# A change to a kernel

A Trainium2 kernel in raw Bass. Each change is traced through the code before it is run; then its result is given, and at the end why.

## The inputs

From the reference program:

~~~python
D_MODEL = 1024
BATCH = 1
SEQ = 2048
DEPTH = 1
DEC_BATCH = 8
DEC_SEQ = 1
PAST_LEN = 512
PAGE_SIZE = 128
D_MIX = D_MODEL
C_CONV = D_MIX // 2
N_HEADS = 8
HEAD_DIM = (D_MIX - C_CONV) // N_HEADS
N_KV_HEADS = 2
GROUP = N_HEADS // N_KV_HEADS
CONV_W = 31
N_IDX_HEADS = 4
IDX_DIM = 64
TOPK_MAX = 256
N_META = 16
NUM_BUCKETS = 32
MAX_DISTANCE = 128
Q_BLOCK = 128
EPS = 1e-6
LN_EPS = 1e-5
PROJ_SIZES = (C_CONV, C_CONV, C_CONV,
              N_HEADS * HEAD_DIM, N_KV_HEADS * HEAD_DIM,
              N_KV_HEADS * HEAD_DIM, N_HEADS * HEAD_DIM,
              N_IDX_HEADS * IDX_DIM, IDX_DIM, N_IDX_HEADS)
PROJ_SPLITS = tuple(int(s) for s in np.cumsum(PROJ_SIZES)[:-1])
D_IN = int(sum(PROJ_SIZES))
kernel_name = "hymba_conformer_dsa_decode_step"
_drawn_inputs = setup_inputs
def setup_inputs(seed: int = 0) -> dict:
    key = jax.random.key(seed)
    ks = jax.random.split(key, 17)
    n_pages = PAST_LEN // PAGE_SIZE
    n_pool = (DEC_BATCH * n_pages * 5) // 4
    nrm = jax.random.normal
    page_table = jax.random.permutation(ks[6], n_pool)[:DEC_BATCH * n_pages].reshape(DEC_BATCH, n_pages).astype(jnp.int32)
    return {
        "x_prompt": nrm(ks[0], (BATCH, SEQ, D_MODEL), jnp.float32),
        "x_sample": nrm(ks[1], (DEC_BATCH, DEC_SEQ, D_MODEL), jnp.float32),
        "cache_k": nrm(ks[2], (DEPTH, n_pool, PAGE_SIZE, N_KV_HEADS, HEAD_DIM), jnp.float32),
        "cache_v": nrm(ks[3], (DEPTH, n_pool, PAGE_SIZE, N_KV_HEADS, HEAD_DIM), jnp.float32),
        "cache_idx_k": nrm(ks[4], (DEPTH, n_pool, PAGE_SIZE, IDX_DIM), jnp.float32),
        "state_conv": 0.5 * nrm(ks[5], (DEPTH, DEC_BATCH, CONV_W - 1, C_CONV), jnp.float32),
        "page_table": page_table,
        "meta_tokens": nrm(ks[7], (N_META, D_MODEL), jnp.float32),
        "rel_bias": 0.5 * nrm(ks[8], (NUM_BUCKETS, N_HEADS), jnp.float32),
        "norm_g": 1.0 + 0.05 * nrm(ks[9], (DEPTH, D_MODEL), jnp.float32),
        "w_in": nrm(ks[10], (DEPTH, D_MODEL, D_IN), jnp.float32) * D_MODEL ** -0.5,
        "conv_w": nrm(ks[11], (DEPTH, CONV_W, C_CONV), jnp.float32) * CONV_W ** -0.5,
        "conv_b": 0.02 * nrm(ks[12], (DEPTH, C_CONV), jnp.float32),
        "conv_ln_g": 1.0 + 0.05 * nrm(ks[13], (DEPTH, C_CONV), jnp.float32),
        "conv_ln_b": 0.02 * nrm(ks[14], (DEPTH, C_CONV), jnp.float32),
        "w_out": nrm(ks[15], (DEPTH, D_MIX, D_MODEL), jnp.float32) * D_MIX ** -0.5,
        "final_norm_g": 1.0 + 0.05 * nrm(ks[16], (D_MODEL,), jnp.float32),
    }
def setup_inputs(seed=0):
    import zlib
    import numpy as np
    out = dict(_drawn_inputs(seed))
    spreads = {}
    factors = {'rel_bias': 3.731, 'conv_b': 5.936, 'conv_ln_g': 3.434, 'conv_ln_b': 8.0}
    for name, (base, spread) in spreads.items():
        noise = np.random.default_rng([zlib.crc32(name.encode()), seed]).standard_normal(out[name].shape)
        drawn = base * np.exp(spread * noise) if base else spread * noise
        out[name] = __import__('jax').numpy.asarray(drawn.astype(out[name].dtype))
    for name, factor in factors.items():
        out[name] = (out[name] * factor).astype(out[name].dtype)
    return out
~~~

## The kernel

This version passes the check below. Parts that the changes do not touch are left out, as marked.

~~~python
import concourse.bass as bass
from concourse import mybir
from contextlib import ExitStack
import math
import numpy as np
f32 = mybir.dt.float32
f32r = mybir.dt.float32r
bf16 = mybir.dt.bfloat16
i32 = mybir.dt.int32
ALU = mybir.AluOpType
ACT = mybir.ActivationFunctionType
AX = mybir.AxisListType
D = 1024
KC = D // 128
SEQ, META = 2048, 16
LP = SEQ + META
P = 128
NT = -(-LP // P)
LAST = NT - 1
LREM = LP - LAST * P
SROW, NS = 32, 8
C = 512
CC = C // 128
NH, HD, NKV, GRP = 8, 64, 2, 4
IH = 4
TAPS = 31
PAST, PAGE = 512, 128
NPAGE = PAST // PAGE
LS = PAST + 1
TOPK_P, TOPK_S = 256, 128
NBUCKET = 32
OFF = dict(ua=0, ub=512, gc=1024, q=1536, k=2048, v=2176, ga=2304, iq=2816, ik=3072, iw=3136)
NAT = 2 * 128 + 64 + IH
NEG = -1.0e30
EPS, LN_EPS = 1e-6, 1e-5
HALF = 8
SLOTS = NT - HALF
HALVES = ([[14, 15, 16], [11, 12, 13], [8, 9, 10]], [[5, 6, 7], [2, 3, 4], [0, 1]])
UNIT = 1024
def width(i):
    return min((i + 1) * P, LP)
def pieces(i):
    return [(a, min(UNIT, width(i) - a)) for a in range(0, width(i), UNIT)]
def t5_bucket(rel):
    n = np.maximum(rel, 0)
    exact = NBUCKET // 2
    large = exact + (np.log(np.maximum(n, 1).astype(np.float32) / np.float32(exact))
                     / np.float32(math.log(128 / exact)) * np.float32(NBUCKET - exact)).astype(np.int32)
    return np.where(n < exact, n, np.minimum(large, NBUCKET - 1))
BANDX = 384
CONST_COLS = dict(ident=(0, 128), causal=(128, 128), e8=(256, 64), e4=(320, 32), iota=(352, 24), kk=(376, NT),
                  ones=(393, 128), e8t=(521, 8), band=(529, BANDX), samp=(529 + BANDX, LS),
                  flip=(529 + BANDX + LS, 128), avg=(529 + BANDX + LS + 128, 128))
NCONST = 529
WIN = 32
WROWS = 2 * WIN
WPT = P // WIN
NWP = WPT * LAST + 1
NW = NWP + NS
CB = 64
NCB = C // CB
USLOT = NT + 1
HROWS = WROWS + WIN
def constants():
    c = np.zeros((128, NCONST + BANDX + LS + 256), np.float32)
    def at(name):
        a, n = CONST_COLS[name]
        return c[:, a:a + n]
# ... lines 69 to 80 left out
    at("iota")[:] = np.tile(np.arange(8), 3)
# ... lines 82 to 88 left out
def part(cst, name):
    a, n = CONST_COLS[name]
    return cst[:, a:a + n]
def tile_rows(i):
    if i == 0:
        return [(0, META, "meta", 0), (META, P - META, "x", 0)]
    if i == LAST:
        return [(0, LREM, "x", LAST * P - META), (SROW, NS, "sample", 0)]
    return [(0, P, "x", i * P - META)]
class Jobs:
    def __init__(self, jobs):
        self.jobs = jobs
    def count(self, n, kinds):
        return sum(1 for j in self.jobs[:n] if j[0] in kinds)
XS = 3
def index_pages(mem):
    return mem.scores[:, 0:NS * NPAGE * 64].rearrange("p (n d) -> p n d", d=64)
def key_pages(mem):
    return mem.uw[:, 0:NS * NPAGE * 128].rearrange("p (n d) -> p n d", d=128)
def load_weights(eng, t, mem, n):
    w3 = t.w_in[0].rearrange("(c p) n -> p c n", p=128)
    cols = chunk_columns(*CHUNKS[n // NCHUNK][n % NCHUNK])
    at = 0
    for a, k in cols:
        eng.dma_start(mem.wst[:, n % 2, :, at:at + k], w3[:, :, a:a + k]).then_inc(mem.w_ld[n % 2], 32 // len(cols))
        at += k
def page_no(eng, ptab, n, cache):
    return eng.value_load(ptab[0:1, n:n + 1], min_val=0, max_val=cache.shape[1] - 1)
def load_known_pages(eng, pages, numbers, cache, dst, pages_in):
    for n in pages:
        eng.dma_start(dst[:, n, :], cache[0, bass.ds(numbers[n], 1)].rearrange("o s n d -> (o s) (n d)")).then_inc(pages_in, 16)
def load_pages(eng, pages, ptab, cache, layout, dst, pages_in):
    for n in pages:
        v = page_no(eng, ptab, n, cache)
        eng.dma_start(dst[:, n, :], cache[0, bass.ds(v, 1)].rearrange(layout)).then_inc(pages_in, 16)
def project_norm_and_keys(nc, t, mem):
# ... lines 125 to 134 left out
    J = Jobs(jobs)
    with ExitStack() as ctx:
        sb = lambda n, s, d=f32: ctx.enter_context(nc.sbuf_tensor(n, s, d))
        sem = lambda n: ctx.enter_context(nc.semaphore(n))
# ... lines 139 to 153 left out
        psum = ctx.enter_context(nc.psum_tensor("psum0", [128, 4, UNIT], f32))
# ... lines 155 to 167 left out
        def x_arrived(eng, i):
            eng.wait_ge(x_in[i % XS], 16 * sum(n_in[i % XS:i + 1:XS]))
        def nat_written(eng, i):
            n = sum(3 * n for n in ([1] * LAST + [2])[i % 2:i + 1:2])
            eng.wait_ge(nat_out[i % 2], 16 * n)
        def slot(i):
            return i if i < HALF else i - HALF
# ... lines 175 to 177 left out
            def load_x(i):
                if i >= XS:
                    sp.wait_ge(xs_done, i - XS + 1)
                if i == LAST:
                    sp.wait_ge(zeroed, 1)
                for p0, n, what, r0 in tile_rows(i):
                    src = {"meta": t.meta_tokens, "x": t.x_prompt[0], "sample": t.x_sample[:, 0, :]}[what]
                    sp.dma_start(xst[p0:p0 + n, i % XS, :], src[r0:r0 + n, :]).then_inc(x_in[i % XS], 16)
            def write_natural(i):
                sp.wait_ge(nat_done, i + 1)
                n = natst[:, i % 2]
                for p0, rows, what in ([(0, P, "p")] if i < LAST else [(0, LREM, "p"), (SROW, NS, "s")]):
                    r = slice(i * P, i * P + rows)
                    ko = t.nk_p[0, 0, r] if what == "p" else t.nk_s[0, :, 0]
                    vo = t.nv_p[0, 0, r] if what == "p" else t.nv_s[0, :, 0]
                    io = t.nik_p[0, 0, r] if what == "p" else t.nik_s[0, :, 0]
                    q = slice(p0, p0 + rows)
                    sp.dma_start(ko.rearrange("t n d -> t (n d)"), n[q, 0:128]).then_inc(nat_out[i % 2], 16)
                    sp.dma_start(vo.rearrange("t n d -> t (n d)"), n[q, 128:256]).then_inc(nat_out[i % 2], 16)
                    sp.dma_start(io, n[q, 256:320]).then_inc(nat_out[i % 2], 16)
# ... lines 198 to 255 left out
            def square(i):
                x_arrived(act, i)
                if i:
                    act.wait_ge(sq_done, i)
                nc.scalar.activation(sq[:, :], xst[:, i % XS, :], ACT.Square, accum_out=ssq[:, i:i + 1]).then_inc(sq_done, 1)
# ... lines 261 to 287 left out
            def scale(i):
                dve.wait_ge(rstd_done, i + 1)
                if i >= 2:
                    dve.wait_ge(pe_job, J.jobs.index(("xT", i - 2)) + 1)
                nc.vector.scalar_tensor_tensor(xs[:, i % 2, :], xst[:, i % XS, :], rstd[:, i:i + 1], gb[:, :], ALU.mult, ALU.mult)\
                  .then_inc(xs_done, 1)
# ... lines 294 to 339 left out
INDEXER = [("iq", 0), ("iq", 1)]
OTHERS = [("q", j) for j in range(4)] + [(a, j) for j in range(4) for a in ("ub", "ua")] + \
        [(a, j) for a in ("gc", "ga") for j in range(4)]
IQ_AT = 3
CHUNKS = (INDEXER + OTHERS, OTHERS[:IQ_AT] + INDEXER + OTHERS[IQ_AT:])
NCHUNK = len(CHUNKS[0])
SCORE_AT = {(0, 0): 0, (0, 13): 1, (1, 6): 2}
GROUPS = [[16, 15, 14], [13, 12, 11, 10], [9, 8, 7, 6, 5, 4, 3, 2]]
GMAX = max(len(g) for g in GROUPS)
SCOLS = max(sum(width(i) for i in g) for g in GROUPS)
score_col = lambda g, k: sum(width(i) for i in GROUPS[g][:k])
selected = lambda g: sum(len(x) for x in GROUPS[:g])
SEARCH = 8
TINY = 2.0 ** -100
GATES = ("gc", "ga")
def chunk_columns(name, j):
    if name in ("q", "ga"):
        return [(OFF[name] + 64 * j, 64), (OFF[name] + 256 + 64 * j, 64)]
    return [(OFF[name] + 128 * j, 128)]
KEYS = [range(a, min(a + UNIT // P, NT)) for a in range(0, NT, UNIT // P)]
KEYS_AT = (1, 15)
ROWS_AT, PAGES_AT = (1, 9), ((1, 17), (1, 18), (1, 20), (1, 21))
def select_jobs():
    jobs, late = [], []
    def put_late():
        jobs.extend(late)
        late.clear()
# ... lines 367 to 393 left out
def project_and_select(nc, t, mem):
# ... lines 395 to 404 left out
    with ExitStack() as ctx:
        sb = lambda n, s, d=f32: ctx.enter_context(nc.sbuf_tensor(n, s, d))
        sem = lambda n: ctx.enter_context(nc.semaphore(n))
# ... lines 408 to 439 left out
        psum = ctx.enter_context(nc.psum_tensor("psum1", [128, 4, UNIT], f32))
# ... lines 441 to 463 left out
        def made(eng, m):
            if staged_jobs[m][1] in GATES:
                eng.wait_ge(staged, m + 1)
            else:
                eng.wait_ge(combined, sum(1 for s in staged_jobs[:m + 1] if s[1] not in GATES))
        ut_out = [sem(f"ut_out{s}") for s in range(2)]
        def slot_written(eng, m):
            eng.wait_ge(out_s[m % 2], 16 * sum(dmas(s[1]) for s in staged_jobs[m % 2:m + 1:2]))
        def slot_free(eng, m):
            _, kind, j, h, b = staged_jobs[m]
            if kind == "ua":
                eng.wait_ge(pe_job, ut_of[h, j, b][1] + 1)
            else:
                slot_written(eng, m)
        def slots(h, b):
            tiles = HALVES[h][b]
            return tiles[0] - (HALF if h == 0 else 0), len(tiles)
        def write_masks(eng, g):
            for k, i in enumerate(GROUPS[g]):
                eng.wait_ge(mask_ready, selected(g) + k + 1)
                eng.dma_start(t.d_mask[i, :, 0:width(i)], scores[:, score_col(g, k):].bitcast(bf16)[:, 0:width(i)])\
                   .then_inc(mask_out[k], 16)
        score_jobs = [n for n, j in enumerate(jobs) if j[0] == "score"]
        score_no = {n: m for m, n in enumerate(score_jobs)}
        act_no = lambda n: n + 1 - sum(1 for s in staged_jobs if s[0] <= n)
        block = ctx.enter_context(nc.Block())
        @block.sync
        def _(sp):
            def load_w(n):
                sp.wait_ge(w_lo, n - 1)
                load_weights(sp, t, mem, n)
# ... lines 495 to 568 left out
            for k in range(GMAX):
                sp.wait_ge(mask_out[k], 16 * sum(1 for g in GROUPS if k < len(g)))
        @block.gpsimd
        def _(pool):
            def low(n):
                pool.wait_ge(w_hi, n + 1)
                nc.gpsimd.tensor_tensor(out=wl[:, n % 2], in0=wst[:, n % 2], in1=wh[:, n % 2].bitcast(f32),
                                        op=ALU.subtract).then_inc(w_lo, 1)
# ... lines 577 to 606 left out
            def high(n):
                act.wait_ge(w_ld[n % 2], 32 * (n // 2 + 1))
                if n >= 2:
                    act.wait_ge(pe_job, lastjob[uses[n - 2]] + 1)
                nc.scalar.activation(wh[:, n % 2], wst[:, n % 2], ACT.Copy).then_inc(w_hi, 1)
# ... lines 612 to 700 left out
            def arrived(n):
                if n in stage_no:
                    pe.wait_ge(staged, stage_no[n] + 1)
                else:
                    pe.wait_ge(act_job, act_no(n))
# ... lines 706 to 779 left out
        def _(dve):
            V = nc.vector
            dr = V.drain
            TT = lambda out, a, b, op: V.tensor_tensor(out=out, in0=a, in1=b, op=op)
# ... lines 784 to 791 left out
            for gno, tiles in enumerate(GROUPS):
                G = len(tiles)
# ... lines 794 to 801 left out
                for c, i in enumerate(tiles):
                    if gno:
                        for k, x in enumerate(GROUPS[gno - 1]):
                            if score_col(gno - 1, k) < score_col(gno, c + 1) and score_col(gno, c) < score_col(gno - 1, k + 1):
                                dve.wait_ge(mask_out[k], 16 * sum(1 for g in GROUPS[:gno] if k < len(g)))
                    for head in range(IH):
                        for a, n in pieces(i):
# ... lines 809 to 851 left out
                def inside():
                    TT(gef[:, :], T[:, 0, :], lo[:, 0, :], ALU.is_le)
                    TT(num[:, :], T[:, 0, :], hi[:, 0, :], ALU.is_ge)
                    TT(jj[:, :], lo[:, 0, :], hi[:, 0, :], ALU.add)
                    dr()
                    TT(fall[:, :], gef[:, :], num[:, :], ALU.max)
                    V.tensor_scalar(jj[:, :], jj[:, :], 0.5, None, ALU.mult)
                    dr()
                    V.copy_predicated(out=T[:, 0, :], mask=fall[:, :], data=jj[:, :])
                    dr()
                def count(at, into):
                    for c, i in enumerate(tiles):
                        V.tensor_scalar(hit[:, 0:width(i)], sc[c], at[:, c:c + 1] if len(at.shape) == 2 else at[:, c], 0.0,
                                        ALU.is_ge, ALU.add, accum_out=into[:, c:c + 1])
                        dr()
                def narrow():
                    count(T[:, 0, :], T[:, 1, :])
                    TT(ge[:, :], T[:, 1, :], kt[:, :], ALU.is_ge)
                    TT(lt[:, :], T[:, 1, :], kt[:, :], ALU.is_lt)
                    dr()
                    V.copy_predicated(out=lo[:, :, :], mask=B3(ge[:, :]), data=T[:, :, :])
                    V.copy_predicated(out=hi[:, :, :], mask=B3(lt[:, :]), data=T[:, :, :])
                    dr()
                inside()
                narrow()
                V.tensor_scalar(gef[:, :], ge[:, :], 8.0, -4.0, ALU.mult, ALU.add)
                TT(num[:, :], T[:, 1, :], k4[:, :], ALU.subtract)
                dr()
                TT(num[:, :], num[:, :], gef[:, :], ALU.add)
                dr()
                TT(num[:, :], num[:, :], slope[:, :], ALU.mult)
                dr()
                TT(T[:, 0, :], T[:, 0, :], num[:, :], ALU.add)
                dr()
                inside()
                narrow()
                def between():
                    TT(gap[:, :, :], lo[:, :, :], hi[:, :, :], ALU.subtract)
                    TT(num[:, :], lo[:, 1, :], k4[:, :], ALU.subtract)
                    dr()
                    V.reciprocal(jj[:, :], gap[:, 1, :])
                    dr()
                    V.scalar_tensor_tensor(num[:, :], num[:, :], 0.75, jj[:, :], ALU.mult, ALU.mult)
                    dr()
                    V.scalar_tensor_tensor(num[:, :], num[:, :], 0.125, gap[:, 0, :], ALU.add, ALU.mult)
                    dr()
                    TT(T[:, 0, :], lo[:, 0, :], num[:, :], ALU.subtract)
                    dr()
                    TT(T[:, 0, :], T[:, 0, :], hi[:, 0, :], ALU.min)
                    dr()
                for op_lo, op_hi, guess in ((ALU.is_le, ALU.is_gt, tiny), (ALU.is_lt, ALU.is_equal, zero)):
                    between()
                    V.tensor_scalar(gef[:, :], lo[:, 0, :], 0.0, None, op_lo)
                    dr()
                    V.scalar_tensor_tensor(upd[:, :], hi[:, 0, :], TINY, gef[:, :], op_hi, ALU.mult)
                    dr()
                    V.copy_predicated(out=T[:, 0, :], mask=upd[:, :], data=guess[:, :])
                    dr()
                    narrow()
                with V.Fori(0, SEARCH - 4):
                    between()
                    narrow()
                def eight_below():
                    for c, i in enumerate(tiles):
                        s = sc[c]
                        V.tensor_scalar(run[:, 0:width(i)], s, hi[:, 0, c:c + 1], NEG, ALU.is_ge, ALU.mult)
                        dr()
                        TT(run[:, 0:width(i)], run[:, 0:width(i)], s, ALU.add)
                        dr()
                        V.max(m8[:, c, :], run[:, 0:width(i)])
                        dr()
                    TT(jj[:, :], kt[:, :], hi[:, 1, :], ALU.subtract)
                    TT(num[:, :], lo[:, 0, :], m8[:, :, 7], ALU.is_ge)
                    dr()
                    V.tensor_scalar(more[:, :], jj[:, :], 8.0, None, ALU.is_gt)
                    dr()
                    TT(more[:, :], more[:, :], num[:, :], ALU.is_gt)
                    dr()
                    V.tensor_reduce(flag[:, 0:1], more[:, :], AX.X, ALU.max)
                    dr()
                    V.transpose(flagT[:, :], flag[:, :])
                    dr()
                    V.tensor_reduce(flagi[:, :], flagT[:, :], AX.X, ALU.max)
                    dr()
                    return sum(V.value_load(flagi[32 * q:32 * q + 1, 0:1], min_val=0, max_val=1) for q in range(4))
                left = V.alloc_register(f"left{gno}")
                V.reg_mov(left, eight_below())
                with V.While(left):
                    V.tensor_copy(T[:, 0, :], m8[:, :, 7])
                    dr()
                    narrow()
                    V.reg_mov(left, eight_below())
                V.tensor_scalar(jc[:, :], jj[:, :], 8.0, -1.0, ALU.min, ALU.add)
                dr()
                TT(hot[:, :, :], iota, B8(jc[:, :]), ALU.is_equal)
                dr()
                TT(hot[:, :, :], hot[:, :, :], m8[:, :, :], ALU.mult)
                dr()
                V.tensor_reduce(T[:, 0, :], hot[:, :, :], AX.X, ALU.add)
                dr()
                TT(hot[:, :, :], m8[:, :, :], B8(T[:, 0, :]), ALU.is_gt)
                dr()
                V.tensor_reduce(above[:, :], hot[:, :, :], AX.X, ALU.add)
                dr()
                TT(tie_room[:, :], jj[:, :], above[:, :], ALU.subtract)
                dr()
                for c, i in enumerate(tiles):
                    w = width(i)
                    s, e, k = sc[c], hit[:, 0:w], run[:, 0:w]
                    V.tensor_scalar(e, s, T[:, 0, c:c + 1], None, ALU.is_equal)
                    dr()
                    V.tensor_tensor_scan(k, e, e, 0.0, ALU.add, ALU.max)
                    dr()
                    V.scalar_tensor_tensor(k, k, tie_room[:, c:c + 1], e, ALU.is_le, ALU.mult)
                    dr()
                    V.scalar_tensor_tensor(scores[:, score_col(gno, c):].bitcast(bf16)[:, 0:w], s, T[:, 0, c:c + 1], k,
                                           ALU.is_gt, ALU.add).then_inc(mask_ready, 1)
                    dr()
TILE_ORDER = [LAST] + list(range(LAST - 1, -1, -1))
NQ, QA = 4, 32
BANKA = 512 // NW
CONV_JOBS = [(q, a, min(BANKA, QA - a)) for q in range(NQ) for a in range(0, QA, BANKA)]
PER_Q = len(CONV_JOBS) // NQ
CONV_STEPS = [(2, 3, 3, 4, 4), (6, 7, 7, 8, 8), (10, 11, 11, 12, 12), (14, 15, 15, 16, 16)]
CONV_STEP = [x for q in CONV_STEPS for x in q]
NORM = [[LAST]] + [[i - 1, i] for i in range(LAST - 1, 0, -2)]
SUM_STEP = [18 + 3 * k for k in range(len(NORM))]
SQ_STEP = [s + 3 for s in SUM_STEP]
TURN_STEP = [s + 5 for s in SUM_STEP]
def attend_and_convolve(nc, t, mem):
    pairs = [(LAST, GRP - 1)] + [(i, j) for i in TILE_ORDER[1:] for j in range(GRP)]
    sides = lambda p: 2 if p else 1
    first_step = lambda n: 1 + GRP * (n - 1) if n else 0
    last_step = lambda n: GRP * n
    sides_before = lambda p: 2 * p - 1 if p else 0
    NP_ = len(pairs)
    ujobs = [("S", 0)]
    LBANK = 512
    first_logits = len(ujobs)
    bank_pieces = lambda i: [(a, min(LBANK, width(i) - a)) for a in range(0, width(i), LBANK)]
    for p, (i, j) in enumerate(pairs):
        ujobs += [("L", p, side, a, k) for side in range(sides(p)) for a, k in bank_pieces(i)]
    u_no = {j: n for n, j in enumerate(ujobs)}
    nblk = lambda i: -(-width(i) // P)
    per = lambda p: 2 if p else 4
    groups = lambda p: [(b, min(per(p), nblk(pairs[p][0]) - b)) for b in range(0, nblk(pairs[p][0]), per(p))]
    ptjobs = [("page", 0), ("page", 1), ("own", 0)] + [("page", b) for b in range(2, NS)] + [("sT", 0), ("sP", 0)]
    for p, (i, j) in enumerate(pairs):
        ptjobs += [("T", p, b, k) for b, k in groups(p)]
        if p and j == GRP - 1:
            ptjobs.append(("R", p))
        ptjobs += [("C", e) for e in range(len(CONV_JOBS)) if CONV_STEP[e] == p]
        ptjobs += [("M", k) for k in range(len(NORM)) if SUM_STEP[k] == p]
        ptjobs += [("V", k) for k in range(len(NORM)) if SQ_STEP[k] == p]
        ptjobs += [("Y", k, i) for k in range(len(NORM)) if TURN_STEP[k] == p for i in NORM[k]]
    pt_no = {j: n for n, j in enumerate(ptjobs)}
    tjobs = [j for j in ptjobs if j[0] == "T"]
    t_no = {j: n for n, j in enumerate(tjobs)}
    pv_after = lambda p: NS + 1 + sum(len(groups(x)) for x in range(p + 1))
    tile_no = {i: n for n, i in enumerate(TILE_ORDER)}
    band0 = lambda i: max(0, (i - 1) * P)
    LW = NT * P
    with ExitStack() as ctx:
        sb = lambda n, s, d=f32: ctx.enter_context(nc.sbuf_tensor(n, s, d))
        sem = lambda n: ctx.enter_context(nc.semaphore(n))
        kh, kl = mem.kh, mem.kl
        vs = sb("vs", [128, NT, 128])
        L = sb("L", [128, 4, LW])
        yc = sb("yc", [128, NW, P])
        early = yc[:, :, :].rearrange("p n c -> p (n c)")
        band = sb("band", [128, NH, 2 * P])
        bm = sb("bm", [128, 2, NH, 2 * P])
        q16 = sb("q16", [128, NKV, P], f32r)
        band16 = sb("band16", [128, P + LREM])
        mask = sb("mask", [128, 2, LP], bf16)
        qt = sb("qt", [128, 2, NH, P], f32r)
        gate = sb("gate", [128, 2, GRP, P])
        pts = sb("pts", [128, 3, 4 * P])
        rb = sb("rb", [128, 2, GRP, P])
        mix = sb("mix", [128, 2, GRP, P])
        es = sb("es", [128, 2, NH])
        ri = sb("ri", [128, 2, NH])
        rx = sb("rx", [128, GRP, 2, HD])
        mx = sb("mx", [128, 4, 8])
        nm = sb("nm", [128, 4])
        bc = early[0:32, 0:LS]
        sS = early[0:NS * NH, LS:2 * LS]
        m16 = early[0:NS, 2 * LS:3 * LS]
        qp = early[:, 3 * LS:3 * LS + NS * NS * NH].rearrange("p (a b) -> p a b", a=NS)
        rel = sb("rel", [32, NH])
        relrep = sb("relrep", [32, NS, NH])
        own = early[0:NS, 3 * LS + NS * NS * NH:3 * LS + NS * NS * NH + 256]
        ownT = sb("ownT", [128, NS])
        flags_at = 3 * LS + NS * NS * NH + 256
        m16b = early[0:NS, flags_at:flags_at + LS // 2 + 1].bitcast(bf16)[:, 0:LS]
        smx, ssum = sb("smx", [NS * NH, 1]), sb("ssum", [NS * NH, 1])
        spick = sb("spick", [NS * NH, NS])
        sown = sb("sown", [NS, NS * NH])
        som = sb("som", [128, GRP, NS])
        uw = mem.uw[:, :].rearrange("p (n c) -> p n c", c=2 * QA)
        ht = sb("ht", [128, WIN, 2 * QA])
        flip = sb("flip", [128, 2, 128])
        cbt = sb("cbt", [128, P])
        spare = uw[:, :, :].rearrange("p a b -> p (a b)")
        cT = spare[:, 0:2 * C].rearrange("p (s g t) -> p s g t", s=2, t=P)
        y2 = spare[:, 2 * C:2 * C + (NS + 1) * P].rearrange("p (n c) -> p n c", c=P)
        s1, s2 = sb("s1", [128, 2, NS + 1]), sb("s2", [128, 2, NS + 1])
        mean, var, rs = sb("mean", [128, 2, NS + 1]), sb("var", [128, 2, NS + 1]), sb("rs", [128, 2, NS + 1])
        ve, mhalf = sb("ve", [128, NS + 1]), sb("mhalf2", [128, NS + 1])
        s1_done, sub_done, y2_done, s2_done, rs_done, turn_zero = [sem(x) for x in
            ("s1_done", "sub_done", "y2_done", "s2_done", "rs_done", "turn_zero")]
        ptab = mem.ptab
        U = ctx.enter_context(nc.psum_tensor("psU", [128, 2, UNIT], f32))
        PT = ctx.enter_context(nc.psum_tensor("psT", [128, 2, 512], f32))
        OT = ctx.enter_context(nc.psum_tensor("psO", [128, 2, 512], f32))
        logits_bank = lambda n: U[:, (n - first_logits) // 2 % 2, (n - first_logits) % 2 * LBANK:][:, 0:LBANK]
        kpage = key_pages(mem)
        vpage = L[:, 2:4, :].rearrange("p a b -> p (a b)")[:, 0:NS * NPAGE * 128].rearrange("p (n d) -> p n d", d=128)
        c_in, band_in, v_in, s_in, pg_in = sem("c_in2"), sem("band_in"), sem("v_in"), sem("s_in"), mem.pg_in
        vp_in = sem("vp_in")
        q_in = [sem(f"q_in{s}") for s in range(2)]
        m_in = [sem(f"m_in{s}") for s in range(2)]
        g_in = [sem(f"g_in{s}") for s in range(2)]
        pe_u, dve_u = sem("pe_u"), sem("dve_u")
        pe_pt, act_pt, pe_pv = sem("pe_pt"), sem("act_pt"), sem("pe_pv")
        nm_ready, exp_done, ri_ready, bm_ready, tile_done = sem("nm_ready"), sem("exp_done"), sem("ri_ready"), sem("bm_ready"), sem("tile_done")
        mix_out = [sem(f"mix_out{s}") for s in range(2)]
        rel_done, m16_done, s_neg, s_exp, s_norm = sem("rel_done"), sem("m16_done"), sem("s_neg"), sem("s_exp"), sem("s_norm")
        vpp_in = sem("vpp_in")
        spick_done, som_done, pad_done, vpad_done = sem("spick_done"), sem("som_done"), sem("pad_done"), sem("vpad_done")
        q16_zero, mix_zero, b16_in = sem("q16_zero"), sem("mix_zero"), sem("b16_in")
        uw_in, ht_in, uw_zero, pstep, fc_in, conv_out = [sem(x) for x in
            ("uw_in", "ht_in", "uw_zero", "pstep", "fc_in", "conv_out")]
        cT_out = [sem(f"cT_out{s}") for s in range(2)]
        yn_done = sem("yn_done")
        last_conv = lambda q: pt_no["C", (q + 1) * PER_Q - 1] + 1
        act_copies = lambda job: 1 + sum(1 for j in ptjobs[:pt_no[job]] if j[0] != "C")
        def norm_windows(k, at):
            if NORM[k][0] == LAST:
                return at[:, NWP - 1:NW]
            return at[:, 0:WPT * LAST].rearrange("p (w i) c -> p w i c", i=LAST)[:, :, NORM[k][0]:NORM[k][1] + 1]
        def norm_flat(k, at):
            return at[:, 0:NS + 1] if NORM[k][0] == LAST else at[:, 0:2 * WPT].rearrange("p (w i) -> p w i", i=2)
        norm_count = lambda k: NS + 1 if NORM[k][0] == LAST else 2 * WPT
        turned = {i: n for n, i in enumerate(i for tiles in NORM for i in tiles)}
        block = ctx.enter_context(nc.Block())
        hp = NS * NPAGE // 2
        masks_loaded = lambda n: 16 * (n // 2 + (1 if n % 2 else NH))
        q_loaded = lambda n: 16 * (n // 2 + (1 if n % 2 else 2))
        def tile_of_step(p):
            return pairs[p][0] if 0 <= p < NP_ and pairs[p][1] == GRP - 1 else None
        @block.sync
        def _(sp):
            sp.dma_start(qp[:, :, :].rearrange("p a b -> p (a b)"), t.d_qs).then_inc(s_in, 16)
            sp.dma_start(own[:, 0:128], t.nk_s[0, :, 0].rearrange("b n d -> b (n d)")).then_inc(s_in, 16)
            sp.dma_start(own[:, 128:256], t.nv_s[0, :, 0].rearrange("b n d -> b (n d)")).then_inc(s_in, 16)
            sp.dma_start(m16b[:, :], t.d_mask[LAST, SROW:SROW + NS, 0:LS]).then_inc(s_in, 16)
            sp.dma_start(bc[:, :], t.consts[0:32, NCONST + BANDX:NCONST + BANDX + LS]).then_inc(c_in, 16)
            sp.dma_start(rel[:, :], t.rel_bias).then_inc(c_in, 16)
            def load_tile(n):
                i = TILE_ORDER[n]
                s = n % 2
                if n >= 2:
                    sp.wait_ge(tile_done, n - 1)
                if n == 0:
                    sp.wait_ge(q16_zero, 1)
                    for side in range(NKV):
                        at = slice(64 * side, 64 * side + 64)
                        sp.dma_start(q16[:, side, at].rearrange("p (h t) -> p h t", t=LREM).bitcast(f32),
                                     t.d_q[i, :, GRP * side:GRP * side + GRP, 0:LREM]).then_inc(q_in[s], 16)
                    for h in range(NH):
                        sp.dma_start(mask[h * LREM:(h + 1) * LREM, s, 0:LP], t.d_mask[i, 0:LREM, 0:LP]).then_inc(m_in[s], 16)
                else:
                    sp.dma_start(qt[:, s].bitcast(f32), t.d_q[i]).then_inc(q_in[s], 16)
                sp.dma_start(gate[:, s], t.d_ga[:, :, i * P:(i + 1) * P].rearrange("c p t -> p c t")).then_inc(g_in[s], 16)
                if n and i >= 2:
                    sp.dma_start(mask[:, s, 0:width(i)], t.d_mask[i, :, 0:width(i)]).then_inc(m_in[s], 16)
            def load_windows(q):
                if q:
                    sp.wait_ge(pe_pt, last_conv(q - 1))
                else:
                    sp.wait_ge(uw_zero, 1)
                    sp.wait_ge(pe_pt, pt_no["page", NS - 1] + 1)
                main = WPT * LAST
                for r in range(2):
                    b = 2 * q + r
                    a0, a1, a2 = CB * r, CB * r + WIN, CB * r + WROWS
                    u = t.d_un[b].rearrange("p s c -> p (s c)")
                    sp.dma_start(ht[a0:a2, :, :].rearrange("p m c -> p (m c)"),
                                 bass.AP(t.d_cw.tensor, b * HROWS * CB, [[CB, WROWS], [1, WIN * CB]])).then_inc(ht_in, 16)
                    sp.dma_start(uw[a1:a2, 0:main, :].rearrange("p (w i) c -> p w (i c)", w=WPT),
                                 u[:, CB:(LAST + 1) * CB].rearrange("(w p) x -> p w x", p=WIN)).then_inc(uw_in, 16)
                    sp.dma_start(uw[a1:a2, main, :], u[0:WIN, NT * CB:USLOT * CB]).then_inc(uw_in, 16)
                    sp.dma_start(uw[a0:a1, LAST:main, :].rearrange("p (w i) c -> p w (i c)", w=WPT - 1),
                                 u[0:P - WIN, CB:(LAST + 1) * CB].rearrange("(w p) x -> p w x", p=WIN)).then_inc(uw_in, 16)
                    sp.dma_start(uw[a0:a1, 0:LAST, :].rearrange("p i c -> p (i c)"), u[P - WIN:P, 0:LAST * CB]).then_inc(uw_in, 16)
                    sp.dma_start(uw[a0:a1, main, :], u[P - WIN:P, LAST * CB:NT * CB]).then_inc(uw_in, 16)
                    sp.dma_start(uw[a0 + 2:a1, NWP:NW, :],
                                 t.state_conv[0, :, :, CB * b:CB * b + CB].rearrange("b k c -> k b c")).then_inc(uw_in, 16)
                    sp.dma_start(uw[a1:a1 + 1, NWP:NW, :], t.d_un[b:b + 1, SROW:SROW + NS, NT, :]).then_inc(uw_in, 16)
            load_tile(0)
            for h in range(NH):
                sp.dma_start(band16[h * LREM:(h + 1) * LREM, :],
                             bass.AP(t.d_r.tensor, P - 1 + h * BANDX, [[NH * BANDX - 1, LREM], [1, P + LREM]])).then_inc(b16_in, 16)
            sp.dma_start(band[:, :, :], bass.AP(t.d_r.tensor, P - 1, [[NH * BANDX - 1, P], [BANDX, NH], [1, 2 * P]])).then_inc(band_in, 16)
            sp.dma_start(vs[:, 0:LAST, :], t.nv_p[0, 0, 0:LAST * P].rearrange("(i p) n d -> p i (n d)", p=P)).then_inc(v_in, 16)
            sp.dma_start(vs[0:LREM, LAST, :], t.nv_p[0, 0, LAST * P:LP].rearrange("p n d -> p (n d)")).then_inc(v_in, 16)
            load_known_pages(sp, range(hp, 2 * hp), mem.numbers, t.cache_v, vpage, vp_in)
            load_tile(1)
            load_windows(0)
            sp.dma_start(flip[:, :, :].rearrange("p a b -> p (a b)"),
                         t.consts[:, NCONST + BANDX + LS:NCONST + BANDX + LS + 256]).then_inc(fc_in, 16)
            for g in range(4):
                sp.dma_start(cbt[WIN * g:WIN * g + WIN, :].rearrange("p (q a) -> p q a", a=QA),
                             t.conv_b[0].rearrange("(q g a) -> g q a", g=4, a=QA)[g:g + 1].to_broadcast([WIN, NQ, QA])).then_inc(fc_in, 16)
            for p in range(NP_ + 3):
                for q in range(NQ - 1):
                    if p == CONV_STEPS[q][-1] + 1:
                        load_windows(q + 1)
                for k, tiles in enumerate(NORM):
                    if p == TURN_STEP[k] + 1:
                        for i in tiles:
                            n = turned[i]
                            sp.wait_ge(act_pt, act_copies(("Y", k, i)))
                            sp.dma_start(t.d_y[:, :, i * P:(i + 1) * P].rearrange("g c t -> c g t"), cT[:, n % 2]).then_inc(cT_out[n % 2], 16)
                if tile_of_step(p - 2) is not None:
                    n = tile_no[tile_of_step(p - 2)]
                    sp.wait_ge(tile_done, n + 1)
                    sp.dma_start(t.d_mix[TILE_ORDER[n]], mix[:, n % 2]).then_inc(mix_out[n % 2], 16)
                    if n + 2 < NT:
                        load_tile(n + 2)
            for s in range(2):
                sp.wait_ge(mix_out[s], 16 * len(TILE_ORDER[s::2]))
                sp.wait_ge(cT_out[s], 16 * len(TILE_ORDER[s::2]))
        @block.gpsimd
        def _(pool):
            G = nc.gpsimd
            G.memset(q16[:, :, :].bitcast(f32), 0.0).then_inc(q16_zero, 1)
            G.memset(uw[:, NWP:NW, :], 0.0).then_inc(uw_zero, 1)
            G.memset(mix[:, 0], 0.0).then_inc(mix_zero, 1)
            load_pages(pool, range(hp), ptab, t.cache_v, "o s n d -> (o s) (n d)", vpage, vpp_in)
            steps = [0]
            def chained(ins):
                steps[0] += 1
                ins.then_inc(pstep, 1)
                pool.wait_ge(pstep, steps[0])
            pool.wait_ge(band_in, 16)
            def band_mask(n):
                i = TILE_ORDER[n]
                s = n % 2
                a, k = band0(i), width(i) - band0(i)
# ... lines 1203 to 1205 left out
                if i >= 2:
                    pool.wait_ge(m_in[s], masks_loaded(n))
                    chained(G.tensor_scalar(mask[:, s, 0:width(i)], mask[:, s, 0:width(i)], -NEG, NEG, ALU.mult, ALU.add))
                else:
# ... lines 1210 to 1217 left out
            def squares(k):
                n = norm_count(k)
                pool.wait_ge(sub_done, k + 1)
                if k == 0:
                    G.memset(cT[:, 0], 0.0).then_inc(turn_zero, 1)
                else:
                    pool.wait_ge(s2_done, k)
                if NORM[k][0] == LAST:
                    to = y2[:, 0:n, :]
                else:
                    to = y2[:, 0:n, :].rearrange("p (w i) c -> p w i c", i=2)
                G.tensor_tensor(out=to, in0=norm_windows(k, yc), in1=norm_windows(k, yc), op=ALU.mult).then_inc(y2_done, 1)
            def inverse_deviation(k):
                n = norm_count(k)
                pool.wait_ge(act_pt, act_copies(("V", k)))
                chained(G.tensor_scalar(ve[:, 0:n], var[:, k % 2, 0:n], 1.0, LN_EPS, ALU.mult, ALU.add))
                G.tensor_tensor(out=rs[:, k % 2, 0:n], in0=ve[:, 0:n], in1=mhalf[:, 0:n], op=ALU.pow).then_inc(rs_done, 1)
# ... lines 1235 to 1246 left out
        def _(act):
            A = nc.scalar
            def evac(job, out, src):
                act.wait_ge(pe_pt, pt_no[job] + 1)
                A.activation(out, src, ACT.Copy).then_inc(act_pt, 1)
            def page_keys(b):
                if b >= 3:
                    act.wait_ge(pe_pv, b - 2)
                evac(("page", b), pts[:, b % 3, :], PT[:, pt_no["page", b] % 2, :])
# ... lines 1256 to 1269 left out
            def exps(p):
                i, j = pairs[p]
                for side in range(sides(p)):
                    act.wait_ge(nm_ready, sides_before(p) + side + 1)
                    b = (2 * p + side) % 4
                    A.activation(L[:, b, 0:width(i)], L[:, b, 0:width(i)], ACT.Exp, bias=nm[:, b:b + 1],
                                 accum_out=es[:, tile_no[i] % 2, j % GRP + 4 * side:j % GRP + 4 * side + 1]).then_inc(exp_done, 1)
# ... lines 1277 to 1316 left out
        def _(dve):
            V = nc.vector
            dr = V.drain
            TT = lambda out, a, b, op: V.tensor_tensor(out=out, in0=a, in1=b, op=op)
# ... lines 1321 to 1332 left out
            def sample_out():
                dve.wait_ge(pe_pv, NS + 1)
                for side in range(2):
                    rows = slice(64 * side, 64 * side + 64)
                    V.tensor_copy(som[rows, :, :], OT[rows, 0, 0:NS * NH].rearrange("p (b g h) -> p g h b", b=NS, g=2)[:, side])
                V.memset(L[:, 2:4, LP:LW], 0.0).then_inc(vpad_done, 1)
                dr().then_inc(som_done, 1)
            def convolved(e, q, a, k):
                c, pt = slice(q * QA + a, q * QA + a + k), PT[:, pt_no["C", e] % 2]
                if e == 0:
                    dve.wait_ge(fc_in, 80)
                dve.wait_ge(pe_pt, pt_no["C", e] + 1)
                TT(yc[:, :, c].rearrange("p n a -> p a n"), pt[:, 0:k * NW].rearrange("p (a n) -> p a n", n=NW),
                   cbt[:, c].unsqueeze(2).to_broadcast([128, k, NW]), ALU.add).then_inc(conv_out, 1)
            def sums(k):
                V.tensor_reduce(norm_flat(k, s1[:, k % 2]), norm_windows(k, yc), AX.X, ALU.add).then_inc(s1_done, 1)
            def subtract_mean(k):
                y, n = norm_windows(k, yc), norm_count(k)
                dve.wait_ge(act_pt, act_copies(("M", k)))
                TT(y, y, norm_flat(k, mean[:, k % 2]).unsqueeze(len(y.shape) - 1).to_broadcast(y.shape), ALU.subtract).then_inc(sub_done, 1)
            def square_sums(k):
                n = norm_count(k)
                dve.wait_ge(y2_done, k + 1)
                V.tensor_reduce(s2[:, k % 2, 0:n], y2[:, 0:n, :], AX.X, ALU.add).then_inc(s2_done, 1)
            def normalise(k):
                y = norm_windows(k, yc)
                dve.wait_ge(rs_done, k + 1)
                TT(y, y, norm_flat(k, rs[:, k % 2]).unsqueeze(len(y.shape) - 1).to_broadcast(y.shape), ALU.mult).then_inc(yn_done, 1)
            def finish(n):
                i = TILE_ORDER[n]
                s = n % 2
                dve.wait_ge(g_in[s], 16 * (n // 2 + 1))
# ... lines 1365 to 1379 left out
            def invert(n):
                V.reciprocal(ri[:, n % 2, :], es[:, n % 2, :])
                dr()
                V.tensor_copy(rx[:, :, :, :], ri[:, n % 2, :].rearrange("p (a g) -> p g a", a=NKV).unsqueeze(3)
                              .to_broadcast([128, GRP, NKV, HD])).then_inc(ri_ready, 1)
# ... lines 1385 to 1438 left out
        def _(pe):
            ident = part(mem.cst, "ident")
            T = nc.tensor
            def take_u(job):
                n = u_no[job]
                if job[0] == "L":
                    pe.wait_ge(dve_u, max(first_logits, n - 3))
                    return logits_bank(n)
                if n >= 2:
                    pe.wait_ge(dve_u, n - 1)
                return U[:, n % 2]
            def take_pt(job):
                n = pt_no[job]
                if n >= 2:
                    back = ptjobs[n - 2]
                    if back[0] == "C":
                        pe.wait_ge(conv_out, back[1] + 1)
                    else:
                        pe.wait_ge(act_pt, act_copies(back))
                return PT[:, n % 2]
            pe.wait_ge(pg_in, 16 * 2 * hp)
            S = take_u(("S", 0))
            def page(b):
                pt = take_pt(("page", b))
                for g in range(NPAGE):
                    last = T.transpose(pt[:, g * P:(g + 1) * P], kpage[:, b * NPAGE + g, :], ident)
                last.then_inc(pe_pt, 1)
# ... lines 1466 to 1505 left out
            def transposes(p, b, k):
                pt = take_pt(("T", p, b, k))
                for side in range(sides(p)):
                    for e in range(k):
                        last = T.transpose(pt[:, (side * k + e) * P:(side * k + e + 1) * P],
                                           L[:, (2 * p + side) % 4, (b + e) * P:(b + e + 1) * P], ident)
                last.then_inc(pe_pt, 1)
# ... lines 1513 to 1529 left out
            def convolve(e, q, a, k):
                pt = take_pt(("C", e))
                if a == 0:
                    pe.wait_ge(ht_in, 32 * (q + 1))
                    pe.wait_ge(uw_in, 224 * (q + 1))
                for x in range(k):
                    for g in range(4):
                        r, c = g // 2, QA * (g % 2) + a + x
                        last = T.matmul(pt[WIN * g:WIN * g + WIN, x * NW:(x + 1) * NW], ht[64 * r:64 * r + WROWS, :, c],
                                        uw[64 * r:64 * r + WROWS, :, c], start=True, stop=True,
                                        tile_position=(64 * r, WIN * g))
                last.then_inc(pe_pt, 1)
            def mean_of(job, x, n):
                T.matmul(take_pt(job)[:, 0:n], flip[:, 1, :], x, start=True, stop=True).then_inc(pe_pt, 1)
            def turn(k, i):
                pt = take_pt(("Y", k, i))
                if i == LAST:
                    T.transpose(pt[:, 0:P], yc[:, NWP - 1, :], ident)
                    for s in range(NS):
                        last = T.matmul(pt[:, P + s * CC:P + (s + 1) * CC], yc[:, NWP + s, :],
                                        flip[:, 0, 0::WIN], start=True, stop=True)
                else:
                    for w in range(WPT):
                        last = T.transpose(pt[:, w * P:(w + 1) * P], yc[:, w * LAST + i, :], ident)
                last.then_inc(pe_pt, 1)
# ... lines 1555 to 1615 left out
FS = 3
W_ORDER = [c for pair in zip(range(CC, KC), range(CC)) for c in pair]
BLOCKS = [[LAST], [0, 1]] + [list(range(i, min(i + 4, LAST))) for i in range(2, LAST, 4)]
def mix_out(nc, t, mem):
    order = [i for b in BLOCKS for i in b]
    NB = len(BLOCKS)
    with ExitStack() as ctx:
        sb = lambda n, s, d=f32: ctx.enter_context(nc.sbuf_tensor(n, s, d))
        sem = lambda n: ctx.enter_context(nc.semaphore(n))
# ... lines 1625 to 1640 left out
        O = ctx.enter_context(nc.psum_tensor("psO3", [128, 2, D], f32))
# ... lines 1642 to 1663 left out
        def _(sp):
            def load_block(k):
                tiles = BLOCKS[k]
                tok = slice(tiles[0] * P, (tiles[-1] + 1) * P)
                w = len(tiles) * P
                if k >= 2:
                    sp.wait_ge(lo_done, sum(len(b) for b in BLOCKS[:k - 1]))
                sp.dma_start(y[:, k % 2, :, 0:w], t.d_y[:, :, tok].rearrange("c p t -> p c t")).then_inc(y_in[k % 2], 16)
                for q in range(NQ):
                    sp.dma_start(gc[QA * q:QA * q + QA, k % 2, :, 0:w],
                                 t.d_gc[q, :, tok].rearrange("(g a) t -> a g t", a=QA)).then_inc(y_in[k % 2], 16)
            def load_am(n):
                if n >= FS:
                    sp.wait_ge(lo_done, n - FS + 1)
                sp.dma_start(am[:, n % FS], t.d_mix[order[n]]).then_inc(a_in[n % FS], 16)
            def load_x(n):
                i = order[n]
                if i == LAST:
                    sp.wait_ge(zeroed, 1)
                if n >= 2:
                    sp.wait_ge(res_done, n - 1)
                for p0, rows, what, r0 in tile_rows(i):
                    src = {"meta": t.meta_tokens, "x": t.x_prompt[0], "sample": t.x_sample[:, 0, :]}[what]
                    sp.dma_start(xr[p0:p0 + rows, n % 2, :], src[r0:r0 + rows, :]).then_inc(x_in[n % 2], 16)
# ... lines 1688 to 1722 left out
            for s in range(2):
                sp.wait_ge(o_out[s], 16 * sum(outs[s::2]))
            sp.wait_ge(uso_out, 64)
        def x_arrived(eng, n):
            eng.wait_ge(x_in[n % 2], 16 * sum(n_x[n % 2:n + 1:2]))
        def out_written(eng, n):
            eng.wait_ge(o_out[n % 2], 16 * sum(([2] + [1] * (NT - 1))[n % 2:n + 1:2]))
        @block.gpsimd
        def _(pool):
            G = nc.gpsimd
            G.memset(xr[:, 0, :], 0.0).then_inc(zeroed, 1)
            def attention_low(c):
                pool.wait_ge(w_hi, W_ORDER.index(c) + 1)
                G.tensor_tensor(out=wl[:, c, :], in0=wst[:, c, :], in1=wh[:, c, :].bitcast(f32), op=ALU.subtract).then_inc(attn_lo, 1)
# ... lines 1737 to 1751 left out
        def _(act):
            A = nc.scalar
            def w_high(c):
                act.wait_ge(w_ld[c % CC], 16 * (NQ + 2))
                A.activation(wh[:, c, :], wst[:, c, :], ACT.Copy).then_inc(w_hi, 1)
# ... lines 1757 to 1762 left out
            def highs(n):
                b, e = block_of[order[n]]
                s = n % FS
                act.wait_ge(block_done, b + 1)
                act.wait_ge(a_in[s], 16 * (n // FS + 1))
                if n >= FS:
                    act.wait_ge(pe_o, n - FS + 1)
                A.activation(fh[:, s, 0:CC], gc[:, b % 2, :, e * P:(e + 1) * P], ACT.Copy)
                A.activation(fh[:, s, CC:KC], am[:, s], ACT.Copy).then_inc(hi_done, 1)
            def squares(n):
                act.wait_ge(res_done, n + 1)
                if n:
                    act.wait_ge(sq_done, n)
                A.activation(sq[:, :], res[:, n % 2, :], ACT.Square, accum_out=ssq[:, n:n + 1]).then_inc(sq_done, 1)
                act.wait_ge(sq_done, n + 1)
                A.activation(ms[:, n:n + 1], ssq[:, n:n + 1], ACT.Sqrt, scale=1.0 / D, bias=eps6[:, :]).then_inc(rstd_done, 1)
# ... lines 1779 to 1800 left out
        def _(dve):
            V = nc.vector
            dr = V.drain
            TT = lambda out, a, b, op: V.tensor_tensor(out=out, in0=a, in1=b, op=op)
            V.memset(eps6[:, :], EPS).then_inc(eps_set, 1)
            n = 0
            def conv_low(c):
                dve.wait_ge(w_hi, W_ORDER.index(c) + 1)
                TT(wl[:, c, :], wst[:, c, :], wh[:, c, :].bitcast(f32), ALU.subtract).then_inc(conv_lo, 1)
            def finish(n):
                s = n % 2
                if n == 0:
                    dve.wait_ge(gf_in, 16)
                dve.wait_ge(rstd_done, n + 1)
                V.reciprocal(rstd[:, n:n + 1], ms[:, n:n + 1])
                dr()
                if n >= 2:
                    out_written(dve, n - 2)
                V.scalar_tensor_tensor(fin[:, s, :], res[:, s, :], rstd[:, n:n + 1], gf[:, :], ALU.mult, ALU.mult).then_inc(fin_done, 1)
# ... lines 1820 to 1839 left out
        def _(pe):
            T = nc.tensor
# ... lines 1842 to 1863 left out
    def __init__(self, cst, iw=None, xh=None, xl=None, ikh=None, ikl=None, scores=None,
                 rrow=None, wst=None, w_ld=None, kh=None, kl=None, iqs=None, uw=None, relu_stage=None, ptab=None, pg_in=None, numbers=None, lg=None, lb=None):
        self.lg, self.lb = lg, lb
        self.wst, self.w_ld = wst, w_ld
        self.kh, self.kl, self.iqs, self.uw, self.relu_stage, self.ptab, self.pg_in = kh, kl, iqs, uw, relu_stage, ptab, pg_in
        self.numbers = numbers
        self.cst, self.iw, self.xh, self.xl, self.ikh, self.ikl = cst, iw, xh, xl, ikh, ikl
        self.scores, self.rrow = scores, rrow
def build(nc, t):
    scratch = lambda name, shape, dt: nc.dram_tensor(name, shape, dt, kind="Internal").ap()
# ... lines 1874 to 1885 left out
    with ExitStack() as ctx:
        sb = lambda n, s, d=f32: ctx.enter_context(nc.sbuf_tensor(n, s, d))
        cst = sb("cst", [128, NCONST])
        lg, lb = sb("lg", [128, CC]), sb("lb", [128, CC])
        with ExitStack() as carry:
            sc = lambda n, s, d=f32: carry.enter_context(nc.sbuf_tensor(n, s, d))
# ... lines 1892 to 1894 left out
            kept = dict(kh=keys, kl=iqs[:, :, :].rearrange("p h t -> p (h t)")[:, 0:NKV * NT * P].rearrange("p (n t) -> p n t", n=NKV),
                        uw=uw, ptab=sc("ptab", [1, NS * NPAGE], i32), pg_in=carry.enter_context(nc.semaphore("pg_in")), numbers=[])
            halves = lambda at: uw[:, at:at + 2 * KC * P].rearrange("p (s x) -> p s x", s=2)
            with ExitStack() as proj:
                sp = lambda n, s, d=f32: proj.enter_context(nc.sbuf_tensor(n, s, d))
                mem = OnChip(cst=cst, lg=lg, lb=lb, iw=sp("iw", [128, NT, IH]),
# ... lines 1901 to 1904 left out
                             w_ld=[proj.enter_context(nc.semaphore(f"w_ld{s}")) for s in range(2)], **kept)
# ... lines 1906 to 1909 left out
INS = ["x_prompt", "x_sample", "cache_k", "cache_v", "cache_idx_k", "state_conv", "page_table", "meta_tokens", "rel_bias",
       "norm_g", "w_in", "conv_w", "conv_b", "conv_ln_g", "conv_ln_b", "w_out", "final_norm_g"]
OUTS = [("y_prompt", (1, SEQ, D)), ("y_sample", (NS, 1, D)), ("nk_p", (1, 1, LP, NKV, HD)), ("nv_p", (1, 1, LP, NKV, HD)),
        ("nik_p", (1, 1, LP, 64)), ("nconv_p", (1, 1, TAPS - 1, C)), ("nk_s", (1, NS, 1, NKV, HD)),
        ("nv_s", (1, NS, 1, NKV, HD)), ("nik_s", (1, NS, 1, 64)), ("nconv_s", (1, NS, TAPS - 1, C))]
def declare(nc, shapes):
    shape_of = dict(OUTS)
    def inp(name):
        shape, dt = shapes[name]
        return nc.dram_tensor(f"in_{name}", shape, dt, kind="ExternalInput").ap()
    def out(name):
        return nc.dram_tensor(f"out_{name}", shape_of[name], f32, kind="ExternalOutput").ap()
# ... lines 1922 to 1951 left out
def kernel(**inputs):
    import concourse.bacc as bacc
    from concourse.bass_utils import run_bass_kernel_spmd
    nc = bacc.Bacc("TRN2", target_bir_lowering=False, num_devices=1)
    arrays = {n: np.ascontiguousarray(inputs[n]) for n in INS}
    arrays["consts"] = constants()
    t = declare(nc, {n: (a.shape, mybir.dt.from_np(a.dtype)) for n, a in arrays.items()})
    build(nc, t)
    r = run_bass_kernel_spmd(nc, [{f"in_{n}": a for n, a in arrays.items()}], core_ids=[0])
    return tuple(r.results[0][f"out_{n}"] for n, _ in OUTS)
~~~

## The check

Each version is built for the chip and then run in the instruction-level simulator with its race detector on. The run must end, and the outputs must be finite and agree with the reference within bounds. A version can fail by a data race, a semaphore race, a deadlock, NaN or inf, wrong values, a read of memory that it has not written, or a refusal by the build. The simulator fills memory that was never written with NaN and refuses most reads of bytes that still belong to an earlier tile. The race detector takes semaphore waits and drains, with what follows from them, as order. Queue order serves between TensorE's matmuls and transposes, except in the row-tile case below; on another engine it does not order a compute instruction's write after an earlier compute instruction's read, whatever the distance. It also counts as data races, when nothing orders them, two engines on one PSUM bank and 32-partition quadrant, reads included; two matmuls from different row tiles of one tiling mode into one bank and quadrant; and two Pool instructions in which different Q7 cores both read or both write the same 16 partitions, the cores being counted from each operand's start partition. A wait on an engine's compute instruction covers its earlier compute instructions. Most reads of SBUF or PSUM bytes last written under another tensor's name are refused, padding included.

## Change 1, to the kernel above

~~~diff
--- before.py
+++ after.py
@@ -967,7 +967,7 @@
                     V.scalar_tensor_tensor(scores[:, score_col(gno, c):].bitcast(bf16)[:, 0:w], s, T[:, 0, c:c + 1], k,
                                            ALU.is_gt, ALU.add).then_inc(mask_ready, 1)
                     dr()
-TILE_ORDER = [LAST] + list(range(LAST - 1, -1, -1))
+TILE_ORDER = [LAST] + [x for i in range(LAST // 2) for x in (LAST - 1 - i, i)]
 NQ, QA = 4, 32
 BANKA = 512 // NW
 CONV_JOBS = [(q, a, min(BANKA, QA - a)) for q in range(NQ) for a in range(0, QA, BANKA)]
~~~

### Trace

1. The diff has one hunk. `TILE_ORDER` changes from 16,15,14,…,0 to `[LAST]` followed by pairs `(LAST - 1 - i, i)`. It feeds `pairs`, `tile_no`, `load_tile`, `band_mask`, `finish`, the slots n % 2 of `mask`, `qt`, `gate` and `mix`, and the semaphores `m_in`, `q_in`, `g_in`, `tile_done` and `mix_out`.

2. The new list in numbers. SEQ + META = 2064, so NT = 17 and LAST = 16; `LAST // 2` is 8. The order is 16, 15, 0, 14, 1, 13, 2, 12, 3, 11, 4, 10, 5, 9, 6, 8, 7. Each of the 17 tiles appears once. `NP_` stays 1 + 16·4 = 65, and `TILE_ORDER[s::2]` still holds 9 and 8 entries, so the closing waits on `mix_out` and `cT_out` keep their totals.

3. Are the conv and norm schedules tied to tile numbers? `CONV_STEPS` and `SUM_STEP` count steps p, while `NORM` and `turned` are built from their own list. The `yc` windows are picked by `NORM[k]`, not by `pairs`. The `ptjobs` and `ujobs` lists are rebuilt from `pairs`, and `take_pt` finds its predecessor by `ptjobs[n - 2]`, so a short tile only shortens the lists. Nothing printed there assumes falling widths.

4. Do the q and gate counts survive? Every n loads `qt` (or `q16` twice for n = 0) and `gate` once. `q_loaded(n)` is 16·(n//2 + 2) for even n: n = 2 gives 48, and the increments on `q_in[0]` are 32 + 16 = 48. `finish` waits for `16 * (n // 2 + 1)` on `g_in[s]`, one per tile of that parity. Both match at n = 2, 8 and 16.

5. Does the mask count survive? The load is conditional: `if n and i >= 2:` increments `m_in[s]` by 16. The expected count is not conditional on i: `masks_loaded = lambda n: 16 * (n // 2 + (1 if n % 2 else NH))`. In the old order the tiles without a load, 1 and 0, stood at n = 15 and 16, with no later tile of either parity, so the formula was exact for every n that waits. In the new order tile 0 is at n = 2 and tile 1 at n = 4, both of parity 0.

6. Running `m_in[0]` by hand:
 - n = 0, tile 16: eight DMAs, total 128; the formula gives 128.
 - n = 2, tile 0: no load, still 128; `band_mask` takes the `else` branch, with no printed wait on masks.
 - n = 4, tile 1: no load, still 128.
 - n = 6, tile 2: one load, total 144. Pool executes `pool.wait_ge(m_in[s], masks_loaded(n))` because i = 2 passes `if i >= 2`; the target is 16·(3 + 8) = 176.

7. Could later loads lift the count to 176? `load_tile(8)` first does `sp.wait_ge(tile_done, 7)`, which needs the tile at n = 6 finished. Its logits should need the mask that Pool is still waiting to convert; the line where the consumer waits for `bm_ready` lies in a left-out part. The question can be settled without it. The even n from 6 to 16 hold tiles 2, 3, 4, 5, 6, 7, six loads, so `m_in[0]` can never exceed 128 + 96 = 224. At n = 14 the target is 16·(7 + 8) = 240, and at n = 16 it is 256. Even with every load issued, these waits cannot be met. Pool therefore cannot finish whatever the hidden lines contain, provided `band_mask` is called for each tile, as the mask conversion requires.

8. Odd parity for comparison: n = 1, 3, 5, …, 15 hold tiles 15, 14, 13, 12, 11, 10, 9, 8, all loaded. n = 3 wants 16·(1 + 1) = 32 and has two loads; n = 15 wants 128 and has eight. This side is exact.

9. Does anything fail before n = 6? `load_tile` reuses a slot only behind `tile_done >= n - 1`, so loading tile 0's `qt` and `gate` into slot 0 follows the end of tile 16. For `L`, each pair rewrites columns 0 to `width(i)` of buffer `(2 * p + side) % 4`, and `exps` and `transposes` address within `width(i)` for tiles below 16, all multiples of 128. A narrow tile reads no stale columns there. `logits`, the loops over `pairs` and part of `band_mask` are left out, so the guards on `L` and `bm` cannot be confirmed; no printed line exposes a race. The transfers to `d_mix` use `TILE_ORDER[n]`, so rows go to the right tile.

10. Does anything make the build refuse? No shape or allocation changes: `mask` stays `[128, 2, LP]`, and the widest tile still fits.

11. Forecast: the Pool queue should stop at the mask wait of tile 2 (n = 6), with 144 against 176 on `m_in[0]`, and the other engines then stall behind it. A deadlock is certain on every schedule, because the semaphore's whole supply is 224 and a later target is 256. A hidden race around `L` or `bm` in the first steps is only a possibility and ranks below it.

Verdict before the run: it deadlocks (chance of passing: 2 in 100).

### Result

The version deadlocked.

~~~text
DeadlockException: Deadlock detected!
simulate(): machine quiescent with 12 timeline(s) still parked — deadlock:
  Core 0: DVE waits for PL, PL waits for SP, SP waits for DVE.
  The program has branches, so an instruction said to be still to come may never run.
  Core 0: DVE is stuck at I-12207 (EventSemaphore, just before kernel.py:1404): bm_ready (Sem197) is 6 and must be >= 7. PL I-10291 (TensorTensor, kernel.py:1216) would add 1, but comes 1 instruction after I-10289, where PL is stuck; 10 more instructions would add to it.
  Core 0: PL is stuck at I-10289 (TensorScalarPtr, kernel.py:1208): m_in0 (Sem185) is 144 and must be >= 176. SP I-9935 (DMACopy, kernel.py:1128) would add 16, but comes 8 instructions after I-9923, where SP is stuck; 4 more instructions would add to it.
  Core 0: SP is stuck at I-9923 (DMACopy, kernel.py:1180): tile_done (Sem198) is 5 and
~~~

## Trying a fix

Steps 5 to 7 found this fault. PL is parked on `m_in0` at 144 of 176 for tile 2 at n = 6, because `masks_loaded` counts loads for tiles 0 and 1 that `if n and i >= 2:` skips. A repair must count only the loads issued.

~~~diff
--- before.py
+++ after.py
@@ -1097,5 +1097,5 @@
         block = ctx.enter_context(nc.Block())
         hp = NS * NPAGE // 2
-        masks_loaded = lambda n: 16 * (n // 2 + (1 if n % 2 else NH))
+        masks_loaded = lambda n: 16 * (sum(1 for i in TILE_ORDER[n % 2:n + 1:2] if i >= 2) + (0 if n % 2 else NH - 1))
         q_loaded = lambda n: 16 * (n // 2 + (1 if n % 2 else 2))
         def tile_of_step(p):
~~~

Tile 16 counts one and `NH - 1` adds its other seven loads, so the targets are 128 at n = 0, 144 at n = 6 and 224 at n = 16, exactly the supply. Odd n keeps its old targets. Each later load of a slot still follows `tile_done`, so no new semaphore race is expected. What remains is a fault hidden behind the stall, in left-out guards on `L` or `bm` that may assume falling widths; this is the smaller likelihood. Chance of passing: 80 in 100.

The patched version passed the check.

The run confirms that the recounted targets can be met and that nothing hid behind the stall in the simulator; the patched version was not run on a chip. The patch cures the fault: each mask wait still covers its own tile's load, and nothing of the new order or of any overlap is given up. `q_loaded` and the waits on `g_in` need no change, since those loads are issued for every n.

## Why change 1 failed

The deciding rule comes from the code and the message: a wait must not ask for more than the increments that do not themselves depend on that wait can supply. At n = 6 the next load of that slot stands behind `tile_done`, and so behind this wait. In the old order tiles 1 and 0 came last, at n = 15 and 16. No later tile counted past them, so a formula in n alone was exact.

The faulty version was not run on a chip. It would very likely hang there too, since the Trainium skill page on debugging hangs names unsatisfiable semaphore waits as a cause.

The trace in hindsight. The forecast was right. Steps 5 and 6 decided it, and step 7's totals and step 8's odd side recount correctly.

The caller of `band_mask` in step 7, and in step 9 the writes to `L` columns and the guards on `L` and `bm`, rested on left-out lines. The result shows the DVE wait on `bm_ready` that step 7 left open. The patched version keeps the new order, so it settles step 9's doubt about a race for the simulator only.

To carry over. When a loop order changes, recount every closed-form semaphore target whose increments are conditional on the item rather than on its position. Compare each wait with the loads issued so far and with the total supply.
